# A change to a kernel

A Trainium2 kernel in Tile. Each change is traced through the code before it is run; then its result is given, and at the end why.

## The inputs

From the reference program:

~~~python
D_MODEL = 1024
BATCH = 1
SEQ = 256
DEPTH = 2
NSA_HEADS = 8
NSA_KV_GROUPS = 2
NSA_HPG = NSA_HEADS // NSA_KV_GROUPS
NSA_HEAD_DIM = 64
NSA_WIDTH = NSA_HEADS * NSA_HEAD_DIM
NSA_KV_WIDTH = NSA_KV_GROUPS * NSA_HEAD_DIM
NSA_N_KV = 6
CMP_BLOCK = 32
CMP_STRIDE = 16
SEL_BLOCK = 64
SEL_TOP_N = 16
WINDOW = 512
NSA_QBLOCK = 64
POOL_WINDOWS = (2, 4, 8, 16)
POOL_GROUPS = len(POOL_WINDOWS)
POOL_WIDTH = D_MODEL - NSA_WIDTH
POOL_GROUP_DIM = POOL_WIDTH // POOL_GROUPS
A_IN = NSA_WIDTH + NSA_N_KV * NSA_KV_WIDTH + 3 * NSA_HEADS + POOL_WIDTH
GLA_HEADS = 4
GLA_KEY_WIDTH = D_MODEL // 2
GLA_VAL_WIDTH = D_MODEL
GLA_DK = GLA_KEY_WIDTH // GLA_HEADS
GLA_DV = GLA_VAL_WIDTH // GLA_HEADS
GLA_GATE_RANK = 16
GLA_TAU = 16.0
GLA_CHUNK = 64
C_IN = 2 * GLA_KEY_WIDTH + 2 * GLA_VAL_WIDTH + GLA_GATE_RANK
D_FF = 4 * D_MODEL
N_EVEN = (DEPTH + 1) // 2
N_ODD = DEPTH // 2
ALPHA = (2 * DEPTH) ** 0.25
BETA = (8 * DEPTH) ** -0.25
LN_EPS = 1e-5
MASK_VALUE = -1e30
DEPTH_2 = 1
def setup_inputs(seed=0):
    out = dict(first_inputs(seed))
    for name, value in second_inputs(seed + 1).items():
        if name != "x":
            out[name + "_2"] = value
    return out
def setup_inputs(seed=0):
    import zlib
    import numpy as np
    out = dict(_drawn_inputs(seed))
    spreads = {}
    factors = {'a_cmp_pos': 8.0,
     'a_cmp_b1': 21.903,
     'c_gate_b': 5.487,
     'dn_norm_g_2': 2.846,
     'sgu_ln_g_2': 6.026,
     'sgu_ln_b_2': 37.303,
     'spatial_b_2': 2.9,
     'router_group_b_2': 6.204,
     'router_expert_b_2': 32.968,
     'ln2_b_2': 2.858}
    for name, (base, spread) in spreads.items():
        noise = np.random.default_rng([zlib.crc32(name.encode()), seed]).standard_normal(out[name].shape)
        drawn = base * np.exp(spread * noise) if base else spread * noise
        out[name] = __import__('jax').numpy.asarray(drawn.astype(out[name].dtype))
    for name, factor in factors.items():
        out[name] = (out[name] * factor).astype(out[name].dtype)
    return out
~~~

## The kernel

This version passes the check below. Parts that the changes do not touch are left out, as marked.

~~~python
import math
from contextlib import ExitStack
import concourse.bass as bass
import concourse.tile as tile
from concourse import mybir
from concourse._compat import with_exitstack
F32 = mybir.dt.float32
F16 = mybir.dt.float16
I32 = mybir.dt.int32
AF = mybir.ActivationFunctionType
OP = mybir.AluOpType
AX = mybir.AxisListType
WS = 256.0
IWS = 1.0 / WS
# ... lines 15 to 19 left out
class Plan:
# ... lines 21 to 26 left out
    TICK, BUSY = 10240 / 3, 1280.0
    TABLES = {AF.Exp: (0,), AF.Tanh: (0, 10), AF.Gelu: (10,), AF.Ln: (5,)}
    LOAD = 1283.0
    TURN = 105.0
# ... lines 31 to 38 left out
    def __init__(self, nc):
# ... lines 40 to 43 left out
        self.slots = {}
# ... lines 45 to 52 left out
        self.wait, self.margin, self.patient = 100.0, 50, ("DVE",)
# ... lines 54 to 58 left out
        self.keep, self.calm, self.leak, self.cap = None, 100.0, 0.55, 350.0
        self.began = {}
        self.took = {}
        self.PE = self._Engine(self, "PE", nc.tensor)
# ... lines 63 to 66 left out
    def tile(self, shape, name, dtype, tag, slots, psum=False, lead=None):
        handle = (bass.PSumTensorHandle if psum else bass.SBTensorHandle)(f"{name}_v{len(self.tile_tag)}", list(shape), dtype)
        size = mybir.dt.size(dtype)
        for d in shape[1:]:
            size *= d
        if slots is None:
            self.units[handle.name] = next(k for k in (1, 2, 4) if size <= 1024 * k)
            slots = 0
        slots = tuple(range(slots)) if isinstance(slots, int) else tuple(slots)
        n0, _, b0 = self.caps.get(tag, (0, psum, 0))
        self.caps[tag] = (max(n0, max(slots, default=-1) + 1), psum, max(b0, -(-size // 4) * 4))
        self.tile_tag[handle.name] = tag
        self.slots[handle.name] = slots
# ... lines 80 to 82 left out
    def branch(self, flag, bound, body):
        self.flags.append((flag, bound))
        self.segment += 1
        body()
        self.segment += 1
    def _place(self, ap):
# ... lines 89 to 91 left out
        at = self.slot[ap.tensor.name]
        base = self.phys["H", at // 4][:, 256 * (at % 4):] if tag == "H" else self.phys[tag, at]
        if ap.dtype != F32:
            base = base.bitcast(ap.dtype)
        pitch, old = base.ap[0][0], ap.ap[0][0]
        return bass.AP(tensor=base.tensor, offset=base.offset + ap.offset // old * pitch + ap.offset % old,
                       ap=[[pitch, ap.ap[0][1]]] + [list(d) for d in ap.ap[1:]])
    @staticmethod
    def _region(ap):
        t = ap.tensor
        pitch = ap.ap[0][0]
        size = mybir.dt.size(ap.dtype)
# ... lines 104 to 110 stand in the diff
    @staticmethod
    def _free(ap):
        n = 1
        for d in ap.shape[1:]:
            n *= d
        return n
    @staticmethod
    def _run(ap, first):
        n = 1
        for step, count in reversed([d for d in ap.ap[first:] if d[1] > 1]):
            if step != n:
                break
            n *= count
        return n * mybir.dt.size(ap.dtype)
    def _cost(self, eng, method, out, ins, kwargs):
        n = self._free(out)
        if eng == "PE":
            mv = ins[1] if method == "matmul" else ins[0]
            n = self._free(mv) if method == "matmul" else mv.shape[0]
            if mv.dtype == F32:
                if method == "transpose":
                    return 0.85 * n, 0
                return (1.705 * n if n >= 128 else 216.0 if self._free(ins[0]) > 64 else 109.0), 1.667 * n * ins[0].shape[0] / 128
            if method == "transpose":
                return max(27.0, 2.5 + 0.4167 * n), 0
            return max(27.0, 2.5 + 0.4167 * n), 0.4167 * n * ins[0].shape[0] / 128
        psum = any(self._is_psum(a) for a in ins)
        if eng == "ACT":
            return (52.0 if psum else 95.0) + (185.0 if "accum_out" in kwargs else 0.0) + 0.833 * n, 0
        if ins:
            n = max(n, self._free(ins[0]))
        if eng == "DVE":
            fast = method in ("tensor_copy", "tensor_scalar", "memset") and not psum
            col = any(isinstance(kwargs.get(k), bass.AP) for k in ("scalar", "scalar1")) or (
                method == "tensor_scalar" and any(self._free(a) == 1 for a in ins[1:]))
# ... lines 146 to 150 left out
        run = min(self._run(out, 1), self._run(ins[0], 0))
        return 60.0, max(0.4375 * out.nbytes() / run, out.nbytes() / (360.0 if run >= 512 else 180.0))
    def add(self, eng, method, fn, args, kwargs):
        aps = [a for a in args if isinstance(a, bass.AP)]
        named = {k: v for k, v in kwargs.items() if isinstance(v, bass.AP)}
        if "out" in named:
            outs = [named.pop("out")]
        else:
            outs = [aps.pop(0)]
        if "accum_out" in named:
            outs.append(named.pop("accum_out"))
        order = ("lhsT", "in_", "in0", "data0", "rhs", "in1", "identity")
        ins = aps + [named[k] for k in order if k in named] + [v for k, v in named.items() if k not in order]
        me = len(self.ops)
        dur, xfer = self._cost(eng, method, outs[0], ins, kwargs)
        preds, firsts = {}, []
        acc = [(a, False) for a in ins] + [(a, True) for a in outs]
        for ap, wr in acc:
# ... lines 169 to 197 stand in the diff
                         eng == "PE" and ins[0].dtype == F32, table, self.urgent, mode))
    def order(self):
        import heapq
        import numpy as np
        ops = self.ops
        n = len(ops)
        left = [len(o[6]) for o in ops]
        succ = [[] for _ in range(n)]
        uses, queue, born = {}, {}, {}
        for i, o in enumerate(ops):
# ... lines 208 to 211 left out
            for t in o[7]:
                born[t] = i
                for b in self.slots[t] if self.caps[self.tile_tag[t]][1] else (0,):
# ... lines 215 to 240 left out
        size = [0] * (self.segment + 1)
        for o in ops:
            size[o[10]] += 1
        seg, done_to = 0, size[0]
        now = bw = self.makespan = start = 0.0
        array, loaded = 15, None
        fast, at, seen = False, 0, 0.0
        issued, warm, prior = 0, 0, -1
        shape, self.turns, since_other = (128, 128), 0, 1e18
        since = level = last = 0.0
        pe_left = [sum(1 for o in ops if o[0] == "PE" and o[10] == g) for g in range(self.segment + 1)]
# ... lines 252 to 256 left out
        def first(key, t):
# ... lines 258 to 265 left out
        def fit(t):
# ... lines 267 to 304 left out
            half = [u for u in spots if k == 1 and (m >> (u & 2)) & 3 != 3]
            return 4 * best + (half or spots)[0]
        new_at = {}
        def take(i):
            new, taken = {}, []
            for t in ops[i][8]:
                if t not in slot:
                    at = fit(t)
# ... lines 313 to 331 left out
        def clock():
            nonlocal fast, at, seen
            tick = int(now // self.TICK)
            if tick != at:
                fast, at, seen = tick == at + 1 and seen >= self.BUSY, tick, 0.0
        def flow(work):
            nonlocal level, last
            level = min(level - self.leak * (now - last), self.cap) + work
            last = now
# ... lines 341 to 343 left out
        while issued < n:
# ... lines 345 to 354 left out
            while moved:
                moved = False
                for e in ready:
# ... lines 358 to 373 left out
                    if e == "PE" and pick is None and prior >= 0 and ops[prior + 1:prior + 2]:
                        twin = (ops[prior + 1][9], prior + 1)
                        if ops[prior + 1][0] == "PE" and not ops[prior + 1][11] & array and twin in ready[e] and take(twin[1]):
# ... lines 377 to 394 left out
                    while pick is None and ready[e] and len(skipped) < 48:
# ... lines 396 to 399 left out
                        if e == "ACT" and ops[top[1]][13] and loaded not in ops[top[1]][13]:
                            late = late or top
                            skipped.append(top)
                            continue
# ... lines 404 to 415 left out
                    if pick is None:
                        continue
# ... lines 418 to 420 left out
                        dur += self.LOAD
                    if e == "PE":
                        c = ops[pick][11]
                        prior = pick
                        clock()
                        turn = self.TURN if ops[pick][15] != shape else 0.0
                        if turn:
# ... lines 428 to 434 stand in the diff
                        else:
                            array |= c
                            dur = 56.0 if ops[pick][12] else 27.0
                        if not fast:
                            dur *= 2
                        dur += turn
                    self.began[pick] = now
# ... lines 442 to 461 left out
            if self.keep and busy["PE"] <= now and pe_left[seg] and seg % 2 == 0 and any(x[1] < 2 for x in events):
# ... lines 463 to 466 left out
                elif level < 0 and free["P"] and self.began.get(self.keep[1], 1e9) + 500 < now:
# ... lines 468 to 474 left out
                    array = 15
# ... lines 476 to 480 left out
            if not events:
                if issued == done_to:
                    continue
                stuck = [(e, [(i, sorted(ops[i][8] - slot.keys())) for _, i in sorted(ready[e])[:3]]) for e in ready]
                raise RuntimeError(f"no instruction can go: {stuck}, free {free} {heap}")
            now = events[0][0]
            while events and events[0][0] <= now:
                _, kind, i = heapq.heappop(events)
# ... lines 489 to 512 left out
    def issue(self, tc, sbuf, psum):
        order = self.order()
        self.phys = {}
        for tag, slot in sorted({(self.tile_tag[t], k // 4 if t in self.units else k) for t, k in self.slot.items()}):
            _, ps, size = self.caps[tag]
            self.phys[tag, slot] = (psum if ps else sbuf).tile([128, size // 4], F32, name=f"{tag}_{slot}")
        def emit(seg):
            now = 0
            for i in order:
                if i < 0:
                    if seg == now:
                        ap = self.phys[self.keep[0], 0].bitcast(F16)[:, 0:128]
                        tc.nc.tensor.matmul(self.phys["P", ~i][:, 0:128], ap, ap, start=True, stop=True)
                    continue
                now = self.ops[i][10]
                _, fn, args, kwargs = self.ops[i][:4]
# ... lines 529 to 532 left out
        for b, (flag, bound) in enumerate(self.flags):
            value = tc.nc.values_load(self._place(flag))
            with tc.If(value > bound):
                emit(2 * b + 1)
            emit(2 * b + 2)
@with_exitstack
def block_kernel(ctx: ExitStack, tc: tile.TileContext, I: dict, out: bass.AP, dbg=None, stop=None):
    nc = tc.nc
    plan = Plan(nc)
# ... lines 542 to 547 stand in the diff
    psum = ctx.enter_context(tc.tile_pool(name="psum", bufs=1, space=bass.MemoryType.PSUM))
    def dump(name, ap):
        if dbg is not None and name in dbg:
            SP.dma_start(dbg[name], ap)
    def PS(name, banks, dtype=F32):
        return plan.tile([128, 512 if dtype == F32 else 1024], name, dtype, "P", banks, psum=True)
    def K(shape, name, dtype=F32):
        return plan.tile(shape, name, dtype, "k_" + name, 1)
    def A(shape, name, dtype=F32):
        return plan.tile(shape, name, dtype, "H", None)
    def F(shape, name, dtype=F32):
        return plan.tile(shape, name, dtype, "H", None)
    def B(shape, name, dtype=F32):
        return plan.tile(shape, name, dtype, "H", None)
    def C(shape, name, dtype=F32):
        return plan.tile(shape, name, dtype, "H", None)
    def sm(shape, name, dtype=F32, bufs=2):
        return plan.tile(shape, name, dtype, "s_" + name, bufs)
    def bcast_row(src, n):
        return bass.AP(tensor=src.tensor, offset=src.offset, ap=[[0, 128], [1, n]])
    def h4v(ap, n=4):
        return ap.rearrange("p (h t) -> p h t", h=n)
    def bc_free(col, n):
        return col[:, :, None].to_broadcast([col.shape[0], col.shape[1], n])
    def bc_mid(m, n):
        return m[:, None, :].to_broadcast([m.shape[0], n, m.shape[1]])
    LO, HI = (0, 1, 2, 3), (4, 5, 6, 7)
    R = (slice(0, 64), slice(64, 128))
    plan.reserve = dict(P=1)
    plan.blocks = 47
    plan.line = dict(staged="expert", expert="expert")
    plan.quota = dict(stage=14, split=18, staged=12, expert=28, parts=24)
# ... lines 580 to 588 left out
    def like(ap, dst):
        return by_tile(ap) if len(dst.shape) > len(ap.shape) else ap
    class Unit:
        def __init__(self, kp):
            self.kp, self.parts = kp, []
        def at(self, part, k, cols=slice(None)):
            return self.parts[k // self.kp][part][:, k % self.kp, cols]
    def load_unit(srcs, kt, n, name):
        unit = Unit(max(k for k in (1, 2, 4) if k <= kt and k * n <= 1024))
        for k0 in range(0, kt, unit.kp):
            kp = unit.kp
            st = plan.tile([128, kp, n], name + "_s", F32, "H", None, lead=lead[0])
            for src, c0 in srcs:
                SP.dma_start(st[:, :, c0:c0 + src.shape[1]], src[128 * k0:128 * (k0 + kp)].rearrange("(k p) n -> p k n", p=128))
            hl = plan.tile([128, 2, kp, n], name + "_p", F16, "H", None, lead=lead[1])
            h, l = hl[:, 0], hl[:, 1]
            for k in range(kp):
                for c0 in range(0, n, 512):
                    cs = slice(c0, min(n, c0 + 512))
# ... lines 608 to 623 left out
        S.activation(wh, w, AF.Copy, scale=WS)
        V.scalar_tensor_tensor(out=wl, in0=w, scalar=WS, in1=wh, op0=OP.mult, op1=OP.subtract)
        return Pair(wh, wl)
    def formB(po, us, c0, c1, xt, ts=slice(0, 256)):
# ... lines 628 to 637 left out
    def formA(po, us, c0, c1, xt, i, k0=0, first=True, last=True):
# ... lines 639 to 653 left out
    def chunkB(us, xt, banks, name, halves=False, cols=(0, 128, 256, 384)):
# ... lines 655 to 661 left out
        else:
            for m in range(2):
                p = PS(name, banks)
                for mm in range(2):
                    c0 = cols[2 * m + mm]
# ... lines 667 to 675 left out
        V.tensor_tensor(ol, ps, oh, op=OP.subtract)
# ... lines 677 to 683 left out
    def load_gb(g, b, alloc=None):
        alloc = alloc or A
        gt, bt = alloc([128, 1024], "lng"), alloc([128, 1024], "lnb")
# ... lines 687 to 691 left out
    def norm_stats(y, eps):
        st, mv, rs = sm([128, 2, 6], "bns"), sm([128, 2], "bnm"), sm([128, 2], "bnr")
# ... lines 694 to 700 left out
        cs = slice(512 * c, 512 * (c + 1))
        V.scalar_tensor_tensor(out=x[:, cs], in0=y[:, cs], scalar=mean, in1=gb[0][:, cs], op0=OP.subtract, op1=OP.mult)
        V.scalar_tensor_tensor(out=x[:, cs], in0=x[:, cs], scalar=rs, in1=gb[1][:, cs], op0=OP.mult, op1=OP.add)
    def norm(y, gb, eps, x):
        mean, rs = norm_stats(y, eps)
# ... lines 706 to 735 left out
        acc = [None, None]
# ... lines 737 to 777 left out
    ones = K([128, 128], "ones", F16)
    plan.keep = ("k_ones", len(plan.ops))
# ... lines 780 to 788 left out
        G.affine_select(out=m, in_=m, pattern=[[1 if flip else -1, 128]], compare_op=cmp, fill=fill,
                        base=0, channel_multiplier=-1 if flip else 1)
# ... lines 791 to 801 left out
    G.affine_select(out=amask[:, 128:256], in_=amask[:, 128:256], pattern=[[-1, 128]], compare_op=OP.is_ge,
                    fill=NEG, base=0, channel_multiplier=1)
# ... lines 804 to 813 left out
    G.iota(inv, pattern=[[0, 4], [1, 16]], base=1, channel_multiplier=0, allow_small_or_imprecise_dtypes=True)
# ... lines 815 to 817 left out
    ALPHA = 4.0 ** 0.25
    ALPHA2 = 2.0 ** 0.25
    def nsa_layer(x, xt):
# ... lines 821 to 873 left out
        vt, gt = [], []
# ... lines 875 to 998 left out
        U, R = A([128, 4, 256], "U"), A([128, 4, 256], "R")
# ... lines 1000 to 1067 left out
        S.activation(la, la, AF.Exp, scale=-1.0)
        S.activation(la, la, AF.Ln, bias=1.0)
        V.scalar_tensor_tensor(out=la.rearrange("p h t -> p (h t)"), in0=z.rearrange("p h t -> p (h t)"), scalar=0.0,
                               in1=la.rearrange("p h t -> p (h t)"), op0=OP.min, op1=OP.subtract)
# ... lines 1072 to 1078 left out
        S.activation(eb, bc, AF.Exp, scale=1.0 / 16.0)
        S.activation(en, bc, AF.Exp, scale=-1.0 / 16.0)
# ... lines 1081 to 1083 left out
        S.activation(el, el, AF.Exp, scale=1.0 / 16.0)
# ... lines 1085 to 1168 left out
    def mixer(x, xt, then=None):
# ... lines 1170 to 1204 left out
        V.scalar_tensor_tensor(out=g[:, 0], in0=pv[:, :, 0:8], scalar=IWS, in1=bc_mid(al[:, 1], 2), op0=OP.mult, op1=OP.add)
        S.activation(b, pv[:, :, 8:16], AF.Tanh, scale=0.5 * IWS)
        V.tensor_scalar(b, b, 0.5, 0.5, op0=OP.mult, op1=OP.add)
# ... lines 1208 to 1210 left out
        V.scalar_tensor_tensor(out=g[:, 2], in0=g[:, 0], scalar=0.0, in1=g[:, 1], op0=OP.max, op1=OP.add)
        V.scalar_tensor_tensor(out=g[:, 3], in0=g[:, 2], scalar=-1.0, in1=bc_mid(al[:, 0], 2), op0=OP.mult, op1=OP.mult)
# ... lines 1213 to 1433 left out
        gT = new_xt("sgT", alloc=F, tiles=False)
        for c in range(2):
            su = load_k8(win, 4112 + 512 * c, 512, f"su{c}")
            for m in range(2):
                p = PS("psu", FB)
                for mm in range(2):
                    c0 = 128 * (2 * m + mm)
# ... lines 1441 to 1444 left out
                for mm in range(2):
# ... lines 1446 to 1448 left out
                    for i in range(2):
                        po = p[:, 256 * mm + 128 * i:256 * mm + 128 * (i + 1)]
# ... lines 1451 to 1489 left out
    def moe():
        wr = B([128, 8, 20], "wr")
        SP.dma_start(wr[:, :, 0:4], I["router_group_w_2"][0].rearrange("(k p) n -> p k n", p=128))
        SP.dma_start(wr[:, :, 4:20], I["router_expert_w_2"][0].rearrange("(k p) n -> p k n", p=128))
# ... lines 1494 to 1500 left out
        for j in range(2):
            V.tensor_tensor(wgb[:, j], wr, bc_free(gbc[:, j], 20), op=OP.mult)
        one = B([128, 128], "one")
        G.memset(one, 1.0)
        p = PS("pwr", HI)
        wsum = sm([128, 2, 20], "wsum", bufs=1)
        V.tensor_reduce(wsum, wgb.rearrange("p j k n -> p j n k"), axis=AX.X, op=OP.add)
# ... lines 1508 to 1510 left out
        pm, cb, G16 = [], [], []
        mk, xs = [], []
        flag = sm([1, 1], "flag", I32, bufs=1)
        def route(i, y, gb, eps, name):
            p = PS("prt", HI)
            yt = B([128, 8, 128], "yt")
            for b in range(2):
                pt = PS("ptr", ((0, 1), (2, 3))[i])
                for j in range(4):
                    k = 4 * b + j
                    PE.transpose(pt[:, 128 * j:128 * (j + 1)], y[:, 128 * k:128 * (k + 1)], ident)
                S.activation(yt[:, 4 * b:4 * b + 4], h4v(pt), AF.Copy)
                for k in range(4 * b, 4 * b + 4):
                    PE.matmul(p[:, 0:20], yt[:, k], wgb[:, 0, k], start=(k == 0), stop=(k == 7))
            mean, rs = norm_stats(y, eps)
            nrs = sm([128, 1], "nrs")
            V.tensor_scalar(nrs, rs, -1.0, None, op0=OP.mult)
            plan.urgent = i in URGENT
# ... lines 1529 to 1531 left out
            plan.shift = SHIFT if i == 0 else 0
            lg5 = h4v(lg, 5)
            vj, vi = (a.to_broadcast([128, 5, 4, 4]) for a in (lg5[:, :, None, :], lg5[:, :, :, None]))
            cmp, eq, rank = sm([128, 5, 4, 4], "cmp"), sm([128, 5, 4, 4], "ceq"), sm([128, 5, 4], "rank")
            V.tensor_tensor(cmp, vj, vi, op=OP.is_gt)
            V.tensor_tensor(eq, vj, vi, op=OP.is_equal)
            V.tensor_tensor(eq, eq, before[:, None].to_broadcast([128, 5, 4, 4]), op=OP.mult)
            V.tensor_tensor(cmp, cmp, eq, op=OP.add)
            V.tensor_reduce(rank, cmp, axis=AX.X, op=OP.add)
            w = sm([128, 20], "rw")
            gm_, gs, go, ge, wt = w[:, 0:1], w[:, 1:2], w[:, 4:8], w[:, 8:12], w[:, 12:16]
            V.tensor_scalar(go, rank[:, 0], 0.0, None, op0=OP.is_equal)
            m16 = sm([128, 16], "mk", F16)
# ... lines 1545 to 1568 stand in the diff
            for c in range(2):
                cs = slice(512 * c, 512 * (c + 1))
                norm_half(y, mean, rs, gb, x, c)
                S.activation(xh[:, cs], x[:, cs], AF.Copy)
                G.tensor_tensor(xl[:, cs], x[:, cs], xh[:, cs], op=OP.subtract)
            xs.append((xh, xl))
            lge, top, o1, o2 = h4v(lg[:, 4:20]), sm([128, 2, 4], "top"), sm([128, 4, 4], "o1"), sm([128, 4, 4], "o2")
            for r, o in ((0, o1), (1, o2)):
                V.tensor_scalar(o, rank[:, 1:5], float(r), None, op0=OP.is_equal)
                oh = sm([128, 4, 4], "oh")
                V.tensor_tensor(oh, lge, o, op=OP.mult)
                V.tensor_reduce(top[:, r], oh, axis=AX.X, op=OP.add)
            V.tensor_reduce(gm_, lg[:, 0:4], axis=AX.X, op=OP.max)
# ... lines 1582 to 1590 left out
            V.tensor_tensor(o1, o1, bc_free(ge, 4), op=OP.mult)
            V.tensor_tensor(o2, o2, bc_free(wt, 4), op=OP.mult)
            c = sm([128, 16], "cb")
            V.tensor_tensor(h4v(c), o1, o2, op=OP.add)
            ch, cl = sm([128, 16], "cbh", F16), sm([128, 16], "cbl", F16)
            V.tensor_copy(ch, c)
            V.tensor_tensor(cl, c, ch, op=OP.subtract)
            cb.append((c, ch, cl))
            plan.shift = 0
            return x
        return route, lambda x: experts(x, xs, pm, cb, G16, flag)
# ... lines 1602 to 1607 stand in the diff
            banks = (0, 1, 5, 6, 7) if a == 0 else (5, 6, 7)
            for dh in range(4):
                xd = A([128, 2, 2, 128 * np_], "xg", F16) if f16 else A([128, 2, 128 * np_], "xg")
                for dt in range(2):
# ... lines 1612 to 1621 stand in the diff
                            V.tensor_copy(dst, p)
# ... lines 1623 to 1644 stand in the diff
            for n in range(2):
                S.activation(hl[:, 0, n], t[:, n], AF.Copy, scale=WS)
                V.scalar_tensor_tensor(out=hl[:, 1, n], in0=t[:, n], scalar=WS, in1=hl[:, 0, n], op0=OP.mult, op1=OP.subtract)
            return hl
        def load_up(q, f16):
            gu = {}
            for k0 in range(0, 8, 2):
                for e in range(2):
                    t = plan.tile([128, 2, 512], "gu", F32, "H", None, lead="staged" if f16 else "expert")
# ... lines 1654 to 1657 left out
                    if f16:
                        hl = split(t, "guh")
                        ts = [hl[:, 0], hl[:, 1]]
                    for k in range(2):
                        gu[k0 + k, e] = [a[:, :, 256 * k:256 * (k + 1)] for a in ts]
            return gu
        def load_down(q):
            du = {}
            for c in range(2):
                for e in range(2):
                    t = plan.tile([128, 2, 512], "ed", F32, "H", None, lead="staged" if q in DOWN16 else "expert")
                    SP.dma_start(t, wd[2 * q + e, :, 512 * c:512 * (c + 1)].rearrange("(f p) n -> p f n", p=128))
                    if q in DOWN16:
                        t = split(t, "edh")
# ... lines 1672 to 1682 stand in the diff
            if q == qa:
                xg, gT, cws = gather(qa, qb, up16)
            if q == 0:
                acc = [[PS("acc", ((0, 1), (2, 3))[i]) for c in range(2)] for i in range(2)]
            q4, f16 = q - qa, up16
            gu = load_up(q, up16)
            pg = PS("peg", (4, 5))
            for k in range(8):
                lhs = []
                for e in range(2):
# ... lines 1693 to 1699 stand in the diff
            V.scalar_tensor_tensor(out=t1, in0=t1, scalar=cws[:, q4:q4 + 1], in1=pg[:, 256:512], op0=OP.mult, op1=OP.mult)
            du = load_down(q)
            plan.shift = LATER if q == 6 else 0
            f16 = q in DOWN16
            p = PS("peh", (6, 7))
            for f in range(2):
                PE.transpose(p[:, 128 * f:128 * (f + 1)], t1[:, 128 * f:128 * (f + 1)], ident)
            pv = h4v(p[:, 0:256], 2)
            if f16:
                hT = C([128, 2, 2, 128], "hT", F16)
                split_ps(pv, hT[:, 0], hT[:, 1])
            else:
                hT = C([128, 2, 128], "hT")
                S.activation(hT, pv, AF.Copy)
            scale = IWS if f16 else 1.0
# ... lines 1715 to 1729 stand in the diff
        def rest():
            xt = new_xt("x5U")
            for i in range(2):
# ... lines 1733 to 1739 stand in the diff
            sel = [A([16, 8, 128], "sel") for _ in range(2)]
            for q in range(2):
                G.memset(sel[q], 1.0)
                G.affine_select(out=sel[q], in_=sel[q], pattern=[[-1, 8], [0, 128]], compare_op=OP.is_equal, fill=0.0,
                                base=-8 * q, channel_multiplier=1)
            acc2 = [[PS("acc2", ((0, 1), (2, 3))[i]) for c in range(2)] for i in range(2)]
            for e in range(16):
                gu = [load_unit([(wg[e, 512 * u:512 * (u + 1), :], 0)], 4, 256, f"eg{u}") for u in range(2)]
                uu = [load_unit([(wu[e, 512 * u:512 * (u + 1), :], 0)], 4, 256, f"eu{u}") for u in range(2)]
                du = load_unit([(wd[e], 0)], 2, 1024, "ed")
# ... lines 1750 to 1752 left out
                S.activation(cbt, pc[:, 0:256], AF.Copy, scale=0.5 * IWS * IWS)
                pg, pu = PS("peg", HI), PS("peu", HI)
                h = Pair(B([128, 2, 256], "eh", F16), B([128, 2, 256], "el", F16))
                for po, wt in ((pg, gu), (pu, uu)):
                    for f in range(2):
                        formB(po[:, 256 * f:256 * (f + 1)], wt, 128 * f, 128 * (f + 1), xt)
                t1 = B([128, 2, 256], "t1")
                S.activation(t1, h4v(pg, 2), AF.Tanh, scale=0.5 * IWS)
                V.scalar_tensor_tensor(out=t1, in0=t1, scalar=1.0, in1=h4v(pg, 2), op0=OP.add, op1=OP.mult)
                V.tensor_tensor(t1, t1, h4v(pu, 2), op=OP.mult)
                V.tensor_tensor(t1, t1, bc_mid(cbt, 2), op=OP.mult)
                S.activation(h.h, t1, AF.Copy)
                V.tensor_tensor(h.l, t1, h.h, op=OP.subtract)
                for i in range(2):
                    ts = slice(128 * i, 128 * (i + 1))
                    for c in range(2):
                        cs = slice(512 * c, 512 * (c + 1))
                        for k in range(2):
                            PE.matmul(acc2[i][c], h.h[:, k, ts], du.at(0, k, cs), start=(e == 0 and k == 0), stop=False)
                            PE.matmul(acc2[i][c], h.h[:, k, ts], du.at(1, k, cs), start=False, stop=False)
                            PE.matmul(acc2[i][c], h.l[:, k, ts], du.at(0, k, cs), start=False, stop=(e == 15 and k == 1))
            for i in range(2):
                for c in range(2):
                    cs = slice(512 * c, 512 * (c + 1))
                    V.scalar_tensor_tensor(out=y[i][:, cs], in0=acc2[i][c], scalar=IWS / ALPHA2, in1=y[i][:, cs],
                                           op0=OP.mult, op1=OP.add)
            finish()
        def finish():
            for i in range(2):
                xo = A([128, 1024], "xo")
                norm(y[i], gb, EPS / (ALPHA2 * ALPHA2), xo)
                for c in range(2):
# ... lines 1785 to 1791 stand in the diff
        m_gt = tri("m_gt", OP.is_gt, chunk=True, dtype=F16)
        m_full = tri("m_full", OP.is_ge, flip=True, dtype=F16)
        msel = K([128, 2, 128], "msel", F16)
        G.memset(msel, 0.0)
        G.memset(msel[0:64, 0], 1.0)
        G.memset(msel[64:128, 1], 1.0)
        ones1 = K([1, 128], "ones1", F16)
# ... lines 1799 to 1806 stand in the diff
                        channel_multiplier=0)
        c_gt, c_incl = K([128, 64], "c_gt", F16), K([128, 64], "c_incl", F16)
        c_inclf, c_id = K([128, 64], "c_inclf"), K([128, 64], "c_id")
        for r in R:
            for dst, src in ((c_gt, m_gt), (c_incl, m_incl), (c_inclf, m_incl), (c_id, ident)):
                G.tensor_copy(dst[r], src[r, r])
        ip, ifr = K([128, 1], "ip", I32), B([128, 64], "ifr", I32)
        G.iota(ip, pattern=[[0, 1]], base=0, channel_multiplier=1)
        G.iota(ifr, pattern=[[1, 64]], base=0, channel_multiplier=0)
        V.tensor_scalar(ip, ip, 63, None, op0=OP.bitwise_and)
        lev, lev1t = K([128, 6, 64], "lev", F16), K([128, 64], "lev1t", F16)
# ... lines 1818 to 1828 left out
        V.tensor_tensor(lev, ff, bc_free(pf[:, :, 0], 64), op=OP.is_equal)
# ... lines 1830 to 1834 left out
        V.tensor_scalar(lev1t, ff[:, 0], pf[:, 1, 1:2], None, op0=OP.is_equal)
    m_incl = m_gt = m_full = msel = c_gt = c_incl = c_inclf = c_id = lev = lev1t = ones1 = before = identh = slot1 = None
    def run():
        xs, xts = nsa_layer(x, xt)
        for i in range(2):
            dump(f"x1_{i}", xs[i])
        if stop == "nsa":
            return
        xs, xts = mlp(I["mlp_w1"][0], I["mlp_w2"][0], xs, xts, ALPHA, I["ln2_g"][0], I["ln2_b"][0], "x2")
        for i in range(2):
            dump(f"x2_{i}", xs[i])
# ... lines 1846 to 1848 left out
        xs, xts = gla_layer(xs, xts)
        for i in range(2):
            dump(f"x3_{i}", xs[i])
        if stop == "gla":
            return
        xs, xts = mlp(I["mlp_w1"][1], I["mlp_w2"][1], xs, xts, ALPHA, I["ln2_g"][1], I["ln2_b"][1], "x4")
        for i in range(2):
            dump(f"x4_{i}", xs[i])
# ... lines 1857 to 1859 left out
        xs, xts = mixer(xs, xts, route)
        for i in range(2):
            dump(f"x5_{i}", xs[i])
# ... lines 1863 to 1875 left out
def kernel(**inputs):
# ... lines 1877 to 1883 left out
    for name in _INS:
        a = _np.ascontiguousarray(inputs[name])
        arrays[f"in_{name}_dram"] = a
        args[name] = nc.dram_tensor(f"in_{name}_dram", a.shape, _mybir.dt.from_np(a.dtype), kind="ExternalInput").ap()
# ... lines 1888 to 1892 left out
~~~

## The check

Each version is built for the chip and then run in the instruction-level simulator with its race detector on. The run must end, and the outputs must be finite and agree with the reference within bounds. A version can fail by a data race, a semaphore race, a deadlock, NaN or inf, wrong values, a read of memory that it has not written, or a refusal by the build. The simulator fills memory that was never written with NaN and refuses most reads of bytes that still belong to an earlier tile. Tile gives a tile its slot at its first write; tiles of one tag take their slots in the order in which the code first writes them, while other ready work may be reordered; a deadlock over slots is found when the kernel is built.

## Change 1, to the kernel above

~~~diff
--- before.py
+++ after.py
@@ -104,7 +104,12 @@
         p0 = ap.offset // pitch
         lo = ap.offset % pitch
         hi = lo + sum((n - 1) * s for s, n in ap.ap[1:]) + 1
-        return t.name, p0, p0 + ap.ap[0][1], lo * size, hi * size
+        period = None
+        if len(ap.ap) == 3 and ap.ap[2][0] == 1 and ap.ap[2][1] < ap.ap[1][0]:
+            step, run = ap.ap[1][0], ap.ap[2][1]
+            if lo % step + run <= step:
+                period = (step * size, lo % step * size, (lo % step + run) * size)
+        return t.name, p0, p0 + ap.ap[0][1], lo * size, hi * size, period
     def _is_psum(self, ap):
         tag = self.tile_tag.get(ap.tensor.name)
         return tag is not None and self.caps[tag][1]
@@ -169,29 +174,33 @@
             name = ap.tensor.name
             if name not in self.tile_tag:
                 continue
-            _, p0, p1, lo, hi = self._region(ap)
+            _, p0, p1, lo, hi, period = self._region(ap)
             if self.caps[self.tile_tag[name]][1]:
-                p0, p1, lo, hi = 0, 128, 0, 2048
+                p0, p1, lo, hi, period = 0, 128, 0, 2048, None
             h = self.hist.get(name)
             if h is None:
                 h = self.hist[name] = []
                 firsts.append(name)
             keep = []
             for e in h:
-                op, w, a0, a1, b0, b1 = e
+                op, w, a0, a1, b0, b1, ph = e
+                if period and ph and period[0] == ph[0] and (period[2] <= ph[1] or ph[2] <= period[1]):
+                    keep.append(e)
+                    continue
                 hit = op != me and (wr or w) and p0 < a1 and a0 < p1 and lo < b1 and b0 < hi
                 if hit:
                     preds[op] = preds.get(op, False) or (w and not wr)
-                if hit and wr and p0 <= a0 and a1 <= p1 and lo <= b0 and b1 <= hi:
+                if hit and wr and p0 <= a0 and a1 <= p1 and lo <= b0 and b1 <= hi and (not period or ph and period[0] == ph[0] and period[1] <= ph[1] and ph[2] <= period[2]):
                     continue
                 keep.append(e)
-            keep.append((me, wr, p0, p1, lo, hi))
+            keep.append((me, wr, p0, p1, lo, hi, period))
             self.hist[name] = keep
         cols, mode = 0, None
         if eng == "PE":
             mode = tuple(next(k for k in (32, 64, 128) if n <= k) for n in (ins[0].shape[0], self._free(ins[0])))
-            p0 = outs[0].offset // outs[0].ap[0][0]
-            cols = sum(1 << b for b in range(p0 // 32, -(-(p0 + outs[0].ap[0][1]) // 32)))
+            at = ins[0] if mode == (64, 128) else outs[0]
+            p0 = at.offset // at.ap[0][0]
+            cols = sum(1 << b for b in range(p0 // 32, -(-(p0 + at.ap[0][1]) // 32)))
         tiles = {ap.tensor.name for ap, _ in acc if ap.tensor.name in self.tile_tag}
         table = next((self.TABLES[a] for a in args if not isinstance(a, bass.AP) and a in self.TABLES), None) if eng == "ACT" else None
         self.ops.append((eng, fn, args, kwargs, dur, xfer, preds, firsts, tiles, me + self.shift, self.segment, cols,
@@ -428,7 +437,7 @@
                             since_other = 1e18
                         shape = ops[pick][15]
                         self.turns += turn > 0
-                        if c & array:
+                        if turn or c & array:
                             array = c
                             seen += ops[pick][5]
                             flow(ops[pick][5])
@@ -542,6 +551,7 @@
     V, S, G, PE, SP = plan.DVE, plan.ACT, plan.POOL, plan.PE, plan.SP
     GROUPS, DOWN16 = ((0, 4, True), (4, 8, True)), range(2)
     SHIFT = 120
+    SLOTS = 32
     LATER = 0
     URGENT = (1,)
     sbuf = ctx.enter_context(tc.tile_pool(name="sbuf", bufs=1))
@@ -1545,24 +1555,23 @@
             V.scalar_tensor_tensor(out=h4v(m16), in0=rank[:, 1:5], scalar=1.5, in1=bc_free(go, 4), op0=OP.is_lt, op1=OP.mult)
             mk.append(m16)
             p = PS("ppos", HI)
-            PE.matmul(p[:, 0:16], m_full, m16, start=True, stop=(i == 0))
-            if i == 1:
-                PE.matmul(p[:, 0:16], ones, mk[0], start=False, stop=True)
+            PE.matmul(p[:, 0:16], m_full, m16, start=True, stop=True)
             if i == 1:
                 pcnt = PS("pcnt", HI)
                 for j in range(2):
-                    PE.matmul(pcnt[0:1, 0:16], ones[:, 0:1], mk[j], start=(j == 0), stop=(j == 1))
+                    PE.matmul(pcnt[0:1, 16 * j:16 * (j + 1)], ones[:, 0:1], mk[j], start=True, stop=True)
                 cnt = sm([1, 1], "cnt", bufs=1)
-                V.tensor_reduce(cnt, pcnt[0:1, 0:16], axis=AX.X, op=OP.max)
+                V.tensor_reduce(cnt, pcnt[0:1, 0:32], axis=AX.X, op=OP.max)
                 V.tensor_copy(flag, cnt)
             pos = sm([128, 16], "pos")
             V.tensor_tensor(pos, p[:, 0:16], m16, op=OP.mult)
             pm.append(pos)
-            gt = B([128, 16, 64], "gt", F16)
+            if i == 0:
+                G16.append(B([128, 8, 2, 2, SLOTS], "gt", F16))
             for hf in range(2):
-                es = slice(8 * hf, 8 * hf + 8)
-                V.tensor_tensor(gt[:, es], bc_mid(slot1, 8), bc_free(pos[:, es], 64), op=OP.is_equal)
-            G16.append(gt)
+                es, qs = slice(8 * hf, 8 * hf + 8), slice(4 * hf, 4 * hf + 4)
+                V.tensor_tensor(G16[0][:, qs, i], slot1[:, None, None, :].to_broadcast([128, 4, 2, SLOTS]),
+                                h4v(pos[:, es])[:, :, :, None].to_broadcast([128, 4, 2, SLOTS]), op=OP.is_equal)
             plan.urgent = False
             x = A([128, 1024], name)
             xh, xl = B([128, 1024], "xsh", F16), B([128, 1024], "xsl", F16)
@@ -1602,6 +1611,7 @@
     def experts(x, xs, pm, cb, G16, flag):
         wg, wu, wd = I["expert_w_gate_2"][0], I["expert_w_up_2"][0], I["expert_w_down_2"][0]
         half = (slice(0, 64), slice(64, 128))
+        fourth = [slice(32 * r, 32 * (r + 1)) for r in range(4)]
         def gather(a, b, f16):
             np_ = b - a
             xg = []
@@ -1612,10 +1622,10 @@
                     d = 2 * dh + dt
                     ps = [PS("pgx", banks)[:, 0:128 * np_] for _ in range(2 if f16 else 1)]
                     for i in range(2):
-                        g = G16[i][:, 2 * a:2 * b].rearrange("p e s -> p (e s)")
                         for pt in range(2):
-                            PE.matmul(ps[pt if f16 else 0], xs[i][pt][:, 128 * d:128 * (d + 1)], g,
-                                      start=(i == 0 if f16 else i + pt == 0), stop=(i == 1 if f16 else i + pt == 2))
+                            o = ps[pt if f16 else 0].rearrange("p (q e i s) -> p q e i s", e=2, i=2, s=SLOTS)[:, :, :, i]
+                            PE.matmul(o, xs[i][pt][:, 128 * d:128 * (d + 1)], G16[0][:, a:b, i],
+                                      start=(f16 or pt == 0), stop=(f16 or pt == 1))
                     for pt, p in enumerate(ps):
                         dst = xd[:, pt, dt] if f16 else xd[:, dt]
                         if (pt if f16 else dt):
@@ -1623,22 +1633,22 @@
                         else:
                             S.activation(dst, p, AF.Copy)
                 xg.append(xd)
-            gT = B([128, np_, 256], "gT", F16)
+            gT = B([128, np_, 128], "gT", F16)
             pw = PS("pcw", (6, 7))
             p = PS("pgt", (6, 7), F16)
             for n in range(np_):
-                q = a + n
+                gq = G16[0][:, a + n].rearrange("p i e s -> p (i e s)")
+                PE.transpose(p[:, 128 * n:128 * (n + 1)], gq, identh)
                 for i in range(2):
-                    gq = G16[i][:, 2 * q:2 * q + 2].rearrange("p e s -> p (e s)")
-                    PE.transpose(p[:, 256 * n + 128 * i:256 * n + 128 * (i + 1)], gq, identh)
                     for r in (1, 2):
-                        PE.matmul(pw[:, 16 * n:16 * n + 16], gq, cb[i][r], start=(i == 0 and r == 1), stop=(i == 1 and r == 2))
-            V.tensor_copy(gT, p[:, 0:256 * np_].rearrange("p (q t) -> p q t", q=np_))
+                        PE.matmul(pw[:, 32 * n + 16 * i:32 * n + 16 * i + 16], gq, cb[i][r], start=(r == 1), stop=(r == 2))
+            V.tensor_copy(gT, p[:, 0:128 * np_].rearrange("p (q t) -> p q t", q=np_))
             cws = sm([128, 4], "cws")
             for e in range(2):
-                rs = half[e]
-                V.tensor_scalar(cws[rs, 0:np_], pw[rs, 2 * a + e:2 * a + e + 18 * np_ - 17:18],
-                                8.0 * IWS * IWS if f16 else 8.0, None, op0=OP.mult)
+                for i in range(2):
+                    c0 = 16 * i + 2 * a + e
+                    V.tensor_scalar(cws[fourth[2 * e + i], 0:np_], pw[fourth[2 * i + e], c0:c0 + 34 * np_ - 33:34],
+                                    8.0 * IWS * IWS if f16 else 8.0, None, op0=OP.mult)
             return xg, gT, cws
         def split(t, name):
             hl = plan.tile([128, 2, 2, 512], name, F16, "H", None, lead="parts")
@@ -1672,11 +1682,11 @@
                     for f in range(2):
                         du[c, f, e] = (t[:, 0, f], t[:, 1, f]) if q in DOWN16 else (t[:, f],)
             return du
-        def products(po, lhs, rhs, first, last):
+        def products(po, rows, lhs, rhs, first, last):
             pairs = [(0, 0), (0, 1), (1, 0)][:3 if len(lhs[0]) == 2 else 1]
             for n, (a, b) in enumerate(pairs):
-                for e in range(2):
-                    PE.matmul(like(po[half[e]], rhs[e][b]), lhs[e][a], rhs[e][b], start=(first and n == 0), stop=(last and n == len(pairs) - 1),
+                for rs, l, r in zip(rows, lhs, rhs):
+                    PE.matmul(like(po[rs], r[b]), l[a], r[b], start=(first and n == 0), stop=(last and n == len(pairs) - 1),
                               skip_group_check=True)
         for q in range(8):
             qa, qb, up16 = next(g for g in GROUPS if q < g[1])
@@ -1693,7 +1703,7 @@
                     cs = slice(64 * (2 * q4 + e), 64 * (2 * q4 + e + 1))
                     xd = xg[k // 2]
                     lhs.append((xd[:, 0, k % 2, cs], xd[:, 1, k % 2, cs]) if f16 else (xd[:, k % 2, cs],))
-                products(pg, lhs, [gu[k, e] for e in range(2)], k == 0, k == 7)
+                products(pg, half, lhs, [gu[k, e] for e in range(2)], k == 0, k == 7)
             t1 = C([128, 256], "t1")
             S.activation(t1, pg[:, 0:256], AF.Tanh, scale=0.5 * IWS if f16 else 0.5)
             V.scalar_tensor_tensor(out=t1, in0=t1, scalar=1.0, in1=pg[:, 0:256], op0=OP.add, op1=OP.mult)
@@ -1715,15 +1725,17 @@
             for c in range(2):
                 py = PS("pey", (6, 7))
                 for f in range(2):
-                    lhs = [(hT[:, 0, f, half[e]], hT[:, 1, f, half[e]]) if f16 else (hT[:, f, half[e]],) for e in range(2)]
-                    products(py, lhs, [du[c, f, e] for e in range(2)], f == 0, f == 1)
+                    at = [(i, e) for i in range(2) for e in range(2)]
+                    cols = [fourth[2 * e + i] for i, e in at]
+                    lhs = [(hT[:, 0, f, cs], hT[:, 1, f, cs]) if f16 else (hT[:, f, cs],) for cs in cols]
+                    products(py, fourth, lhs, [du[c, f, e] for _, e in at], f == 0, f == 1)
                 ys = C([128, 2, 512], "ys", F16)
                 S.activation(ys[:, 0], py, AF.Copy, scale=scale)
                 V.scalar_tensor_tensor(out=ys[:, 1], in0=py, scalar=scale, in1=ys[:, 0], op0=OP.mult, op1=OP.subtract)
-                for i in range(2):
-                    for pt in range(2):
-                        PE.matmul(acc[i][c], gT[:, q4, 128 * i:128 * (i + 1)], ys[:, pt], start=(q == 0 and pt == 0),
-                                  stop=(q == 7 and pt == 1))
+                for pt in range(2):
+                    for i in range(2):
+                        PE.matmul(acc[i][c], gT[half[i], q4], ys[half[i], pt], start=(q == 0 and pt == 0),
+                                  stop=(q == 7 and pt == 1), skip_group_check=True)
         plan.shift = 0
         gb = load_gb(I["ln2_g_2"][0], I["ln2_b_2"][0], F)
         y = [resid(acc[i], x[i], 1.0 / (16.0 * ALPHA2)) for i in range(2)]
@@ -1733,7 +1745,7 @@
                 to_xt(xt, i, x[i])
             combT = B([16, 256], "combT")
             for i in range(2):
-                V.scalar_tensor_tensor(out=cb[i][0], in0=pm[i], scalar=64.5, in1=cb[i][0], op0=OP.is_gt, op1=OP.mult)
+                V.scalar_tensor_tensor(out=cb[i][0], in0=pm[i], scalar=SLOTS + 0.5, in1=cb[i][0], op0=OP.is_gt, op1=OP.mult)
                 p = PS("pcb", HI)
                 PE.transpose(p[0:16, 0:128], cb[i][0], ident)
                 V.tensor_copy(combT[:, 128 * i:128 * (i + 1)], p[0:16, 0:128])
@@ -1785,7 +1797,7 @@
                     cs = slice(512 * c, 512 * (c + 1))
                     SP.dma_start(out[0, 128 * i:128 * (i + 1), cs], xo[:, cs])
         finish()
-        plan.branch(flag, 64, rest)
+        plan.branch(flag, SLOTS, rest)
     def constants():
         nonlocal m_incl, m_gt, m_full, msel, c_gt, c_incl, c_inclf, c_id, lev, lev1t, ones1, before, identh, slot1
         m_incl = tri("m_incl", OP.is_ge, flip=True, chunk=True, dtype=F16)
@@ -1799,8 +1811,8 @@
         G.memset(ones1, 1.0)
         identh = K([128, 128], "identh", F16)
         G.tensor_copy(identh, ident)
-        slot1 = K([128, 64], "slot1", F16)
-        G.iota(slot1, pattern=[[1, 64]], base=1, channel_multiplier=0, allow_small_or_imprecise_dtypes=True)
+        slot1 = K([128, SLOTS], "slot1", F16)
+        G.iota(slot1, pattern=[[1, SLOTS]], base=1, channel_multiplier=0, allow_small_or_imprecise_dtypes=True)
         before = K([128, 4, 4], "before")
         G.memset(before, 1.0)
         G.affine_select(out=before, in_=before, pattern=[[1, 4], [-1, 4]], compare_op=OP.is_gt, fill=0.0, base=0,
~~~

### Trace

1. The hunks, in order.
- `_region` returns a sixth item `period`, for access patterns with three entries.
- The history loop in `add` compares phases and stores seven-item entries. `cols` for mode (64, 128) comes from the stationary operand.
- In `order`, `if turn or c & array`.
- `SLOTS = 32`.
- `route`: position counts are per token tile, `pcnt` uses 32 columns, and one G16 tile `[128, 8, 2, 2, 32]` replaces two `[128, 16, 64]`.
- `fourth` is added. `gather` writes strided PSUM outputs into `pgx`.
- gT is `[128, np_, 128]`, pw has stride 32 per pair, and cws is filled in four pieces.
- `products` takes `rows`, and its first call passes `half`.
- py is built in four 32-row pieces, and the acc matmuls contract over 64 rows.
- `rest` compares with `SLOTS + 0.5`, the branch bound is `SLOTS`, and `slot1` is `[128, 32]`.

2. Can the period test drop a real dependency? An entry with period (step, a, b) covers bytes k*step + [a, b). The guard `lo % step + run <= step` stops a run from wrapping. Two entries with equal byte step and disjoint phases share no byte. Example: `[:, 0:2, 0:256]` and `[:, 0:2, 256:512]` of an F32 `[128, 2, 512]` tile give (2048, 0, 1024) and (2048, 1024, 2048), which are disjoint. A step of 0 from a broadcast fails `ap.ap[2][1] < ap.ap[1][0]`. An entry whose period is None never takes the skip.

3. Can pruning lose an older writer? An old entry is removed only when it was hit, so the new op already depends on it. If the new period is None, the new entry answers every later overlap in its range. If the new one is periodic, the old one must have the same step and a phase inside it. Transitive order holds. PSUM entries set `period` to None and cover 0 to 2048, so they order as before. The tuple unpacking and the append both have seven items. Any other user of `_region` would stand in left-out lines and is not judged.

4. The `cols` and `turn` changes feed the time model and the choice of the next PE op. `preds` is computed before them and is untouched, so a wrong guess there costs time or order among ready ops, not a dependency. Whether a new order could exhaust the heap rests on left-out slot code.

5. Positions. `p[:, 0:16]` is m_full times m16, a running count inside one tile of 128 tokens, and `start=True, stop=True` closes the group. For i = 1 the carry from mk[0] is gone, which fits slots per tile. The counts go to `pcnt[0:1, 0:16]` and `[0:1, 16:32]`, each with start. The second start clears bits but not data, by the Trainium skill's PSUM page, and the first group is finished. The reduction reads columns 0:32, all written.

6. G16 writes. With i = 0, hf = 0: out is `G16[0][:, 0:4, 0]`, shape [128, 4, 2, 32]. The scalar side is `h4v(pos[:, 0:8])`, [128, 4, 2], so expert 2h + t lands at q = h, e = t. hf = 1 gives experts 8 to 15 at q = 4 to 7. i = 1 fills the other 64 columns of each q. The tile is created once at i == 0, and all 1024 elements are written before `gather`. Its 2048 bytes replace two tiles of 2048, so space shrinks. slot1 holds 1 to 32, and an unselected token has pos 0 and matches nothing.

7. Gather. For a = 0, b = 4, the view `(q e i s)` of 512 columns with index i has steps 128, 64, 1 and counts 4, 2, 32. The moving operand has the same counts, with steps 128, 32, 1. That is 256 columns, inside one bank. In F16 mode each pt has its own bank. i = 0 then i = 1 write disjoint columns, each with start and stop, and neither is accumulated afterwards. Does the second start harm the first? It clears only bits. The copy reads all 512 columns, which both i have written. Group (4, 8) repeats this with q offset 4.

8. gT and pw. gq has columns (i, e, s), so the transpose puts (i, e, s) on partitions. n = 3 ends at column 512 of a 1024-column F16 bank, and the copy reads 0:512. pw for n = 3, i = 1 takes columns 112:128. The pair r = 1, r = 2 opens and closes before the next group starts in that bank. The transposes go to the other of banks 6 and 7, as both tiles are live.

9. cws. For (e, i), rows `fourth[2i + e]` of pw are read at 16i + 2a + e + 34n. The weight of expert 2(a + n) + e, tile i, lies at 32n + 16i + 2(a + n) + e, the same number. With a = 4, i = 1, e = 1, n = 3 it is 25 + 102 = 127, which is written. The destination is `fourth[2e + i]`. For (e, i) = (0, 1) the input starts at partition 64 and the output at 32. Is that legal on VectorE? There is one PSUM input and 32 partitions on quadrant starts. The Trainium skill's Vector engine page tracks input and output start quadrants separately, and its hang needs two SBUF inputs, which this lacks. All 128 rows of cws are written, columns 0:4.

10. Gate and up products. lhs columns 64(2q4 + e) hold (i, s) for expert e, so pg rows are (e, i, s), the order of cws. `rows=half` keeps the former output slices.

11. Down products. hT columns are (e, i, s). `cols` for at = (0,0), (0,1), (1,0), (1,1) are fourth[0], [2], [1], [3], and the output rows are fourth[0] to [3], so py is (i, e, s). The rhs list takes du of e = 0, 1, 0, 1, and the zip lengths are all four. Each first matmul (f = 0, n = 0) has start, so does a later start wipe a neighbour's open sum? The PSUM page gives the zero region as bank by 32-partition quadrant, and each output is exactly one quadrant. They are column tiles of one bank on full 128 rows, not different row tiles. The doubt closes.

12. acc matmuls. `gT[half[i], q4]` is [64, 128] and `ys[half[i], pt]` is [64, 512]. Both start at partition 64i and both are ordered (e, s). These are row tiles 0 and 64, which may run together, and different row tiles into one bank and quadrant would raise a collision. acc[0][c] lies in banks 0 and 1, acc[1][c] in 2 and 3, from `PS("acc", ((0, 1), (2, 3))[i])`. Row tile 0 only writes acc[0], and row tile 64 only acc[1]. Start occurs at q = 0, pt = 0 for each bank. q = 7, pt = 1 stops. q = 3 to 4 changes gT and leaves the sums open.

13. Overflow. A token with pos 33 in its tile matches no slot. flag is the larger per-tile count, so 33 > 32 takes `rest`, and `pm > 32.5` keeps exactly those weights there. A count of 32 fits wholly. `SLOTS` is bound before every use, and slot1 is made at the width the broadcast asks for.

14. Weighing. Index orders agree through pos, G16, pg, cws, py and acc, no operand is unwritten, and the banks stay apart. The riskiest new access is the pair of 64-row matmuls, closed by the separate bank pairs for acc[0] and acc[1]. The quadrant-shifted cws writes come next, closed by the 32-row slices in `fourth`. What remains open is slot placement under the altered order, and a builder check on the new patterns. The forecast is a pass.

Verdict before the run: it passes the check (chance of passing: 84 in 100).

### Result

The version passed the check.

## Why change 1 passed

A near version failed with a data race:

~~~text
PsumBankConflict: PSUM bank conflict (core 0): PE WRITE(P_1_111) and the earlier PE WRITE(P_1_111) both use PSUM bank 1, partitions 0-31, and nothing orders them: the earlier instruction is PE instruction #13418 and engine PE is only synchronized with PE instructions through #13396. PSUM collision: two Tensor Engine matmuls from different row tiles (stationary operands at SBUF partitions 0 and 64, tiling mode 32x128) write the same PSUM bank quadrant (partitions 0-127 and 0-127) without ordering. The PE array runs different row tiles of one tiling mode concurrently; on trn2 this is NRT error 1004 (PSUM_COLLISION) at 4 or more fp32 columns per matmul and silently wrong sums at 1-2 columns.
[cut]
~~~

From that version to this one (the hunks that bear on the fault; 4 others are left out):

~~~diff
--- before.py
+++ after.py
@@ -1568,8 +1568,9 @@
             pm.append(pos)
             if i == 0:
-                G16.append(B([128, 16, 2, SLOTS], "gt", F16))
+                G16.append(B([128, 8, 2, 2, SLOTS], "gt", F16))
             for hf in range(2):
-                es = slice(8 * hf, 8 * hf + 8)
-                V.tensor_tensor(G16[0][:, es, i], bc_mid(slot1, 8), bc_free(pos[:, es], SLOTS), op=OP.is_equal)
+                es, qs = slice(8 * hf, 8 * hf + 8), slice(4 * hf, 4 * hf + 4)
+                V.tensor_tensor(G16[0][:, qs, i], slot1[:, None, None, :].to_broadcast([128, 4, 2, SLOTS]),
+                                h4v(pos[:, es])[:, :, :, None].to_broadcast([128, 4, 2, SLOTS]), op=OP.is_equal)
             plan.urgent = False
             x = A([128, 1024], name)
@@ -1639,5 +1638,5 @@
             p = PS("pgt", (6, 7), F16)
             for n in range(np_):
-                gq = slots(a + n)
+                gq = G16[0][:, a + n].rearrange("p i e s -> p (i e s)")
                 PE.transpose(p[:, 128 * n:128 * (n + 1)], gq, identh)
                 for i in range(2):
@@ -1648,6 +1647,6 @@
             for e in range(2):
                 for i in range(2):
-                    rs, c0 = fourth[2 * e + i], 16 * i + 2 * a + e
-                    V.tensor_scalar(cws[rs, 0:np_], pw[rs, c0:c0 + 34 * np_ - 33:34],
+                    c0 = 16 * i + 2 * a + e
+                    V.tensor_scalar(cws[fourth[2 * e + i], 0:np_], pw[fourth[2 * i + e], c0:c0 + 34 * np_ - 33:34],
                                     8.0 * IWS * IWS if f16 else 8.0, None, op0=OP.mult)
             return xg, gT, cws
@@ -1684,9 +1683,9 @@
                         du[c, f, e] = (t[:, 0, f], t[:, 1, f]) if q in DOWN16 else (t[:, f],)
             return du
-        def products(po, lhs, rhs, first, last):
+        def products(po, rows, lhs, rhs, first, last):
             pairs = [(0, 0), (0, 1), (1, 0)][:3 if len(lhs[0]) == 2 else 1]
             for n, (a, b) in enumerate(pairs):
-                for e in range(2):
-                    PE.matmul(like(po[half[e]], rhs[e][b]), lhs[e][a], rhs[e][b], start=(first and n == 0), stop=(last and n == len(pairs) - 1),
+                for rs, l, r in zip(rows, lhs, rhs):
+                    PE.matmul(like(po[rs], r[b]), l[a], r[b], start=(first and n == 0), stop=(last and n == len(pairs) - 1),
                               skip_group_check=True)
         for q in range(8):
@@ -1724,21 +1723,18 @@
                 S.activation(hT, pv, AF.Copy)
             scale = IWS if f16 else 1.0
-            yc = []
             for c in range(2):
                 py = PS("pey", (6, 7))
                 for f in range(2):
-                    lhs = [(hT[:, 0, f, half[e]], hT[:, 1, f, half[e]]) if f16 else (hT[:, f, half[e]],) for e in range(2)]
-                    products(py, lhs, [du[c, f, e] for e in range(2)], f == 0, f == 1)
+                    at = [(i, e) for i in range(2) for e in range(2)]
+                    cols = [fourth[2 * e + i] for i, e in at]
+                    lhs = [(hT[:, 0, f, cs], hT[:, 1, f, cs]) if f16 else (hT[:, f, cs],) for cs in cols]
+                    products(py, fourth, lhs, [du[c, f, e] for _, e in at], f == 0, f == 1)
                 ys = C([128, 2, 512], "ys", F16)
                 S.activation(ys[:, 0], py, AF.Copy, scale=scale)
                 V.scalar_tensor_tensor(out=ys[:, 1], in0=py, scalar=scale, in1=ys[:, 0], op0=OP.mult, op1=OP.subtract)
-                yc.append(ys)
-            for pt in range(2):
-                for c in range(2):
-                    for e in range(2):
-                        for i in range(2):
-                            rs = fourth[2 * e + i]
-                            PE.matmul(acc[i][c ^ e], gT[rs, q4], yc[c ^ e][rs, pt], start=(q == 0 and pt == 0 and c == 0),
-                                      stop=(q == 7 and pt == 1 and c == 1), skip_group_check=True)
+                for pt in range(2):
+                    for i in range(2):
+                        PE.matmul(acc[i][c], gT[half[i], q4], ys[half[i], pt], start=(q == 0 and pt == 0),
+                                  stop=(q == 7 and pt == 1), skip_group_check=True)
         plan.shift = 0
         gb = load_gb(I["ln2_g_2"][0], I["ln2_b_2"][0], F)
~~~

The change cuts the last contraction into 64-row pieces: `PE.matmul(acc[i][c], gT[half[i], q4], ys[half[i], pt]`. Pieces at partitions 0 and 64 are different row tiles. The message says row tiles of one tiling mode run concurrently; it and the Trainium skill's PSUM page forbid unordered writes from them to one bank and quadrant.

Here the row half and the token tile share the index `i`. Row tile 0 writes only `acc[0]`, in banks (0, 1); row tile 64 writes only `acc[1]`, in banks (2, 3). Each bank is filled by one row tile.

The near version used `rs = fourth[2 * e + i]` with `acc[i][c ^ e]`. For i = 0, bank set (0, 1) received rows from 0 (e = 0) and from 64 (e = 1). The likely pair in bank 1 is c = 0, e = 1 at partition 64, then c = 1, e = 0 at partition 0, both into `acc[0][1]`. That fits `P_1_111`, mode 32x128 and partitions 0 and 64. The swap `c ^ e` only staggered the two; it did not order them.

Placing py in the order (i, e, s), through `rows` and `fourth`, lets one 64-row matmul sum both experts for a token tile, so no second row tile needs that bank.

The trace in hindsight. The forecast was right. Step 12 decided it: it named the two row tiles, the collision rule and the separate bank pairs. Recounting gives 8·2·2·32 = 1024 elements and 2048 bytes for G16, columns 112:128 for the last pw piece, and column 127 in step 9, all as written. Step 11 also separated column tiles from row tiles correctly. The pass settles for the check the two doubts left in step 14: slot placement under the altered order, and the builder's view of the new patterns. Step 4 rested partly on left-out scheduler lines. Step 9's quadrant shift passed in the simulator; a chip run is not run.

To carry over. When a matmul's contraction is cut into row pieces, list for each PSUM bank the stationary start partitions that write it; on trn2, two different row tiles of one tiling mode in one bank quadrant need ordering or separate banks, even when all belong to one accumulation.
